# A change to a kernel

A Trainium2 kernel in raw Bass. Each change is traced through the code before it is run; then its result is given, and at the end why.

## The inputs

From the reference program:

~~~python
D_MODEL = 1024
BATCH = 1
SEQ = 128
DEPTH = 2
DEC_BATCH = 1
DEC_SEQ = 256
PAST_LEN = 128
GRID_W = 64
MOD_CHUNKS = 6
EPS = 1e-6
POOL_WIDTH = D_MODEL // 2
POOL_GROUPS = 4
POOL_GROUP_W = POOL_WIDTH // POOL_GROUPS
POOL_WINDOWS = (2, 4, 8, 16)
N_Q_HEADS = 8
N_KV_HEADS = 2
GQA_GROUP = N_Q_HEADS // N_KV_HEADS
HEAD_DIM = 64
ATTN_WIDTH = N_Q_HEADS * HEAD_DIM
KV_WIDTH = N_KV_HEADS * HEAD_DIM
WINDOW = 128
BLOCK = 128
ROPE_BASE = 10000.0
ATTN_SCALE = HEAD_DIM ** -0.5
SSD_HEADS = 16
SSD_HEADDIM = 64
SSD_INNER = SSD_HEADS * SSD_HEADDIM
SSD_GROUPS = 2
HEADS_PER_GROUP = SSD_HEADS // SSD_GROUPS
D_STATE = 128
CONV_W = 5
CHUNK = 128
CONV_CH = SSD_INNER + 2 * SSD_GROUPS * D_STATE
N_BRANCH = 3
D_FF = 4 * D_MODEL
IN_SIZES = (POOL_WIDTH, ATTN_WIDTH, KV_WIDTH, KV_WIDTH, SSD_INNER, CONV_CH, 2 * SSD_HEADS, N_BRANCH * D_MODEL)
IN_COLS = sum(IN_SIZES)
kernel_name = "hybrid_pool_swa_ssd_prefix_dit_step"
~~~

The reference program's inputs, by name, type and shape:

~~~text
x_prompt: float32 [1, 128, 1024]
x_sample: float32 [1, 256, 1024]
cache_k: float32 [1, 2, 128, 2, 64]
cache_v: float32 [1, 2, 128, 2, 64]
state_ssd: float32 [1, 2, 2, 16, 64, 128]
c: float32 [1, 1024]
c_ctx: float32 [1024]
w_mod: float32 [2, 1024, 6144]
b_mod: float32 [2, 6144]
norm1_g: float32 [2, 1024]
norm2_g: float32 [2, 1024]
w_in: float32 [2, 1024, 6944]
pool_w: float32 [2, 4, 128, 128]
pool_scale: float32 [2, 512]
w_pool_o: float32 [2, 512, 1024]
q_norm_g: float32 [2, 64]
k_norm_g: float32 [2, 64]
attn_sink: float32 [2, 8]
w_attn_o: float32 [2, 512, 1024]
conv_w: float32 [2, 5, 1536]
conv_b: float32 [2, 1536]
dt_bias: float32 [2, 2, 16]
a_log: float32 [2, 2, 16]
d_skip: float32 [2, 16]
ssd_norm_g: float32 [2, 1024]
w_ssd_o: float32 [2, 1024, 1024]
w_out: float32 [2, 1024, 1024]
w_mlp1: float32 [2, 1024, 4096]
w_mlp2: float32 [2, 4096, 1024]
~~~

## The kernel

This version passes the check below. Parts that the changes do not touch are left out, as marked.

~~~python
from contextlib import ExitStack
import numpy as np
import concourse.bass as bass
from concourse import mybir
F32 = mybir.dt.float32
F32R = mybir.dt.float32r
ALU = mybir.AluOpType
ACT = mybir.ActivationFunctionType
AX_X = mybir.AxisListType.X
P = 128
D = 1024
KT = D // P
# ... lines 13 to 15 left out
T = CTX + LAT
# ... lines 17 to 38 left out
PPW = 8 + CTX + 8 + LAT + 8
SEG = ((0, CTX), (CTX, T))
STEPS_OF = {"mod1": 1, "mod2": 1, "kvd": 3, "q": 3, "z": 3}
POOL_FILL = (("gpa", 4), ("gpb", 4), ("poa", 2), ("pob", 2))
SSD_FILL = (("gaa", 4), ("aoa", 2), ("gab", 4), ("aob", 2), ("gsa", 4))
# ... lines 44 to 52 left out
def unit_order():
    def run(l, name, n, first=0):
        return [(l, name, i) for i in range(first, first + n)]
    out = []
    for l in range(DEPTH):
# ... lines 58 to 61 left out
        fill = [u for name, n in POOL_FILL + SSD_FILL for u in run(l, name, n)]
        out.append(fill[0])
        for i in range(12):
            out.append(fill[i + 1])
            out += [(0, "mod2", n) for n in FIRST_MOD2.get(("round", i), ()) if l == 0]
        out += fill[13:]
# ... lines 68 to 87 left out
def tile_banks():
# ... lines 89 to 97 left out
    for l, name, i in ORDER:
# ... lines 99 to 119 left out
        fill = [(name, i) for name, n in POOL_FILL for i in range(n)]
        if (name, i) in fill and 0 <= fill.index((name, i)) - MIX_ROUND - 1 < 4:
            claim((l, "pmix", fill.index((name, i)) - MIX_ROUND - 1), free)
# ... lines 123 to 170 left out
def backbone_step(nc, consts, x_prompt, x_sample, cache_k, cache_v, state_ssd, c, c_ctx, w_mod, b_mod, norm1_g,
# ... lines 172 to 194 left out
    with ExitStack() as ctx:
# ... lines 196 to 209 left out
        (ahi_all, ahi), (alo_all, alo) = rows_of("ahi"), rows_of("alo")
        bhi_all, blo_low = sb("bhi", [P, KT, T], F32R), sb("blo", [P, 4, T], F32R)
        bhi, blo = [bhi_all[:, k, :] for k in range(KT)], [blo_low[:, k, :] for k in range(4)]
        gate2_blo = [sb_two_types(f"gate2_{k}", f"blo{k}", [P, T]) for k in range(4, 8)]
        gate2 = [g[:] for g, _ in gate2_blo]
        blo += [lo[:] for _, lo in gate2_blo]
# ... lines 216 to 238 left out
        bank = [ctx.enter_context(nc.psum_tensor(f"bank{i}", [P, 512], F32)) for i in range(4)]
# ... lines 240 to 308 left out
        modrow_ready, modcol_done, modc_ready = sem("modrow_ready"), sem("modcol_done"), sem("modc_ready")
# ... lines 310 to 317 left out
        pT_done, pT_ready, pv_done, attn_hi, attn_ready = (sem("pT_done"), sem("pT_ready"), sem("pv_done"),
                                                           sem("attn_hi"), sem("attn_ready"))
# ... lines 320 to 381 left out
        def _(sp):
# ... lines 383 to 394 left out
            def wide(l, name, i, w, k0, c0):
                issue(l, name, i, w[k0:k0 + 256, c0:c0 + 512], 512)
            def tall(l, name, i, w, k0, c0):
                issue(l, name, i, w[k0:k0 + 512, c0:c0 + 256], 256)
# ... lines 399 to 497 left out
                    for name, i in later[0:MOD_GAP]:
                        mod(l + 1, name, i)
                for j in range(64):
                    q, b, kh = j // 16, (j % 8) // 2, j % 2
                    if j % 16 < 8:
                        tall(l, "mlp", j, w_m1_r, l * D + kh * 512, q * 1024 + b * 256)
                    else:
                        tall(l, "mlp", j, w_m2_r, l * DFF + q * 1024 + kh * 512, b * 256)
                    for n in NEXT_MOD.get(j, ()) if later else ():
                        mod(l + 1, *later[n])
            sp.wait_ge(state_out, DEPTH * 64)
            sp.wait_ge(kv_out, DEPTH * 32)
            for b in range(4):
                cols = slice(b * 256, b * 256 + 256)
                sp.wait_ge(out_staged, 2 * b + 2)
                sp.dma_start(y_prompt.rearrange("b s d -> (b s) d")[:, cols], xbuf[:, 0, cols]).then_inc(out_stored, 16)
                sp.dma_start(y_sample.rearrange("b (t s) d -> s (b t) d", s=P)[:, :, cols], xbuf[:, 1:3, cols])\
                    .then_inc(out_stored, 16)
            sp.wait_ge(out_stored, 128)
        @block.tensor
        def _(pe):
            pe.wait_ge(const_loaded, 48)
            nc.tensor.transpose(aux[:, 0:16], crow, ident[0:16, 0:16]).then_inc(ctrans, 1)
            pe.wait_ge(x_loaded, 32)
            for k in range(KT):
                if k >= 4:
                    pe.wait_ge(x_mlp, k - 3)
                for t in range(TT):
                    last = nc.tensor.transpose(bank[k % 4][:, tm_cols(t)], xbuf[:, t, tm_cols(k)], ident)
                last.then_inc(xtrans, 1)
            pe.wait_ge(x_mlp, KT)
            pe.wait_ge(csil_ready, 1)
            pe.wait_ge(c4_ready, 2)
            pe.wait_ge(tri_ready, 3)
            for l in range(DEPTH):
                def claim(tile):
                    b, before = BANKS[tile]
                    if before is not None:
                        signal, value = freed(before)
                        pe.wait_ge(signal, value)
                    return bank[b]
# ... lines 539 to 545 stand in the diff
                        dst = (claim(tile) if first else bank[BANKS[tile][0]])[:, 0:cols]
                        for k in range(4):
                            nc.tensor.matmul(dst, uh[:, k, tm_cols(m)], hi[k0 + k], start=first and k == 0, stop=False)
# ... lines 549 to 554 stand in the diff
                    for t in range(TT):
                        tile = (l, name, 3 * (i // 4) + t)
                        dst = (claim(tile) if kq == 0 else bank[BANKS[tile][0]])[:, 0:cols]
                        for k in range(2):
                            a = 2 * kq + k
                            nc.tensor.matmul(dst, ahi[a][:, tm_cols(t)], uh[:, k, :], start=kq == 0 and k == 0, stop=False)
                            nc.tensor.matmul(dst, alo[a][:, tm_cols(t)], uh[:, k, :], start=False, stop=False)
                            ins = nc.tensor.matmul(dst, ahi[a][:, tm_cols(t)], ul[:, k, :], start=False, stop=kq == 3 and k == 1)
                        ins.then_inc(gemm_step, 1)
                def gemm_mod(of, name, i):
                    n, kq = i // 4, i % 4
                    u = UNIT[of, name, i]
                    pe.wait_ge(raw_loaded[u % RAW], LOADS[u])
                    if of:
                        dst = seg_ps[:, name == "mod2", :]
                    else:
                        dst = (claim((of, name, 0)) if i == 0 else bank[BANKS[of, name, 0][0]])[:]
                    w = raw[u % RAW].rearrange("p (k n) -> p k n", k=2)
                    for k in range(2):
                        a = 60 * (2 * kq + k) + 28 - 4 * n
                        at = 32 * ((2 * kq + k) % 4)
                        ins = nc.tensor.matmul(dst[at:at + 32, :], c4[:, a:a + 32], w[:, k, :], start=i < 2,
                                               stop=i >= (14 if name == "mod1" else 30), skip_group_check=True)
                    ins.then_inc(gemm_step, 1)
                def mod_columns(of, part):
                    n, at = ((4, 384), (8, 416))[part]
                    pe.wait_ge(modrow_ready, of * 2 + part + 1)
                    for j in range(4):
                        ins = nc.tensor.matmul(aux[:, at + 2 * n * j:at + 2 * n * (j + 1)], modrow[:, tm_cols(j)],
                                               comb[:, 0:2 * n], start=True, stop=True, skip_group_check=True)
                    ins.then_inc(modcol_done, 1)
                def row_transposes(of):
                    pe.wait_ge(column_loaded, (of + 1) * 7 * 16)
                    nc.tensor.transpose(aux[:, 0:100], rows_a[:], ident[0:100, 0:100])
                    nc.tensor.transpose(aux[:, 100:148], rows_b[:], ident[0:48, 0:48]).then_inc(ptrans, 1)
                def stats(of, norm, k_range):
                    summed = of or norm
                    for k in k_range:
                        if summed and k == SUMMED - 1:
                            pe.wait_ge(sq_summed, (of * 2 + norm) * (SUMMED - 1))
                        else:
# ... lines 596 to 598 left out
                if l == 0:
# ... lines 600 to 607 left out
                    mod_columns(0, 0)
# ... lines 609 to 619 left out
                if l:
                    mod_columns(l, 1)
# ... lines 622 to 629 left out
                def qk_transposes(tiles):
                    for n in tiles:
                        if n == 0:
                            pe.wait_ge(qkrot_ready, l + 1)
                            if l:
                                pe.wait_ge(modc_ready, l * 2 + 2)
# ... lines 636 to 643 left out
                for name, i in IN_ORDER:
                    gemm_cm(name, i, ahi, alo, 4 * (i % 2), i % 2 == 0, i % 2 == 1)
# ... lines 646 to 651 left out
                pairs = [(t, hp) for t in range(TT) for hp in range(4)]
                def scores(i):
                    t, hp = pairs[i]
                    a, b = (384, 512) if t == 0 else (0, 384)
                    if i >= 1:
                        pe.wait_ge(probs_exp, l * 24 + 2 * i)
                    for h in range(2):
                        part = slice(64 * h, 64 * h + 64)
                        ins = nc.tensor.matmul(seg_ps[:, h, 0:b - a], qT[part, hp, tm_cols(t)], kT[part, hp // 2, a:b],
                                               start=True, stop=t == 0)
                    if t:
                        at = P if t == 1 else 0
                        for h in range(2):
                            ins = nc.tensor.matmul(seg_ps[:, h, at:at + P], mask_r[:, 0, :], mask_r[:, t, :], start=False,
                                                   stop=True)
                    ins.then_inc(scores_ready, 1)
                def prob_transposes(i):
                    t, hp = pairs[i]
                    pe.wait_ge(probs_ready, l * 12 + i + 1)
                    if i >= 1:
                        pe.wait_ge(attn_ready, l * 12 + i)
                    for h in range(2):
                        for n in range(1 if t == 0 else 3):
                            ins = nc.tensor.transpose(y_ps[:, h, tm_cols(n)], prob[:, h, tm_cols(n)], ident)
                    ins.then_inc(pT_done, 1)
                def pv(i):
                    t, hp = pairs[i]
                    pe.wait_ge(pT_ready, l * 12 + i + 1)
                    vcol = slice(64 * (hp // 2), 64 * (hp // 2) + 64)
                    vals = [val[:, 0, vcol]] if t == 0 else [val[:, 1, vcol], val[:, 2, vcol], kvc[:, 1, vcol]]
                    for n, v in enumerate(vals):
                        for h in range(2):
                            ins = nc.tensor.matmul(ybank[64 * h:64 * h + 64, 384:512], v, probT[:, h, tm_cols(n)],
                                                   start=n == 0, stop=n == len(vals) - 1)
                    ins.then_inc(pv_done, 1)
                def pool_mix(g):
                    pe.wait_ge(pooled_ready, l * 4 + g + 1)
                    dst = claim((l, "pmix", g))
                    nc.tensor.matmul(dst[:, 0:CTX], pw[:, g, :], pu[:, g, 8:8 + CTX], start=True, stop=True,
                                     skip_group_check=True)
                    nc.tensor.matmul(dst[:, CTX:T], pw[:, g, :], pu[:, g, 16 + CTX:16 + T], start=True,
# ... lines 693 to 727 stand in the diff
                    ins = nc.tensor.matmul(seg_ps[:, i // 4, tm_cols(i % 4)], adt_slots[:, tm_cols(i)], tri[i % 2], start=True, stop=False,
                                           skip_group_check=True)
# ... lines 730 to 735 stand in the diff
                        nc.tensor.matmul(aux[:, at:at + 16], tri[e], adt[:, at:at + 16], start=True, stop=True,
                                         skip_group_check=True)
                ins = nc.tensor.matmul(aux[:, 96:192], ones, adt, start=True, stop=True, skip_group_check=True)
                ins.then_inc(cum_done, 1)
                def single(g, n):
                    if n or g:
                        pe.wait_ge(aux_free, (l * 2 + g) * 13 + n)
                def seg(g, i):
                    if i or g:
                        pe.wait_ge(seg_taken, (l * 2 + g) * 6 + i)
                    pe.wait_ge(spread_ready, (l * 2 + g) * 6 + i + 1)
                    for half in range(2):
                        part = slice(64 * g + 32 * half, 64 * g + 32 * half + 32)
                        ins = nc.tensor.matmul(seg_ps[:, half, :], acs_row[part, tm_cols(i)],
                                               spread[part, i % 2].rearrange("p h i -> p (h i)"), start=True, stop=True)
# ... lines 751 to 756 stand in the diff
                        ins = nc.tensor.matmul(ybank[:, h * 64:h * 64 + 64], ew[:, (g + t) % 2, h, :],
                                               xbuf[:, t, (g * HG + h) * 64:(g * HG + h) * 64 + 64], start=h == 0, stop=h == 7,
                                               skip_group_check=True)
                    ins.then_inc(ydiag_done, 1)
                for g in range(2):
                    def state_sum(n, t):
                        single(g, n)
                        pe.wait_ge(dtxd_ready, (l * 2 + g) * 4 + {3: 1, 4: 2, 5: 3, 7: 4}[n])
                        nc.tensor.matmul(aux, b_tm[:, t, tm_cols(g)], dtxd[:, {3: 0, 4: 1, 5: 0, 7: 1}[n], :],
                                         start=True, stop=True).then_inc(aux_done, 1)
                    def transposes4(n, src):
                        single(g, n)
                        for j in range(4):
                            ins = nc.tensor.transpose(aux[:, tm_cols(j)], src[:, tm_cols(j)], ident)
                        ins.then_inc(aux_done, 1)
                    def yoff(n, t, e, s):
                        single(g, n)
                        a, b = CV[t]
                        nc.tensor.matmul(aux, bc_cm[:, 2 + g, a:b], st[:, s, :], start=True, stop=True).then_inc(aux_done, 1)
                    slot = SSD_SLOTS[g]
                    fill(slot[0])
                    single(g, 0)
                    if g == 0:
                        pe.wait_ge(decay_ready, l + 1)
                    for t, (a, b) in enumerate(CV):
                        ins = nc.tensor.matmul(aux[:, tm_cols(t)], bc_cm[:, g, a:b], bc_cm[:, 2 + g, a:b], start=True, stop=True,
                                               skip_group_check=True)
                    ins.then_inc(aux_done, 1)
                    seg(g, 0)
                    pe.wait_ge(state_loaded, (l * 2 + g + 1) * 32)
                    transposes4(1, stage[:, 1])
                    seg(g, 1)
                    fill(slot[1])
                    transposes4(2, stage[:, 2])
                    seg(g, 2)
                    fill(slot[2])
                    ydiag(g, 0)
                    state_sum(3, 2)
                    seg(g, 3)
                    fill(slot[3])
                    state_sum(4, 1)
                    fill(slot[4])
# ... lines 799 to 805 left out
                    fill(slot[5])
# ... lines 807 to 809 left out
                    fill(slot[6])
# ... lines 811 to 813 left out
                    fill(slot[7])
# ... lines 815 to 818 left out
                for i in range(4):
                    gemm_cm("gsb", i, ahi, alo, 4 * (i % 2), i % 2 == 0, i % 2 == 1)
# ... lines 821 to 830 left out
                for b in range(4):
                    for kh in range(2):
                        if b == 0:
                            pe.wait_ge(ssd_ready, l * KT + 4 * kh + 4)
                        gemm_cm("so", 2 * b + kh, ahi, alo, 4 * kh, kh == 0, kh == 1)
                for b in range(4):
                    for kh in range(2):
                        if b == 0:
                            pe.wait_ge(m_ready, l * KT + 4 * kh + 4)
                        gemm_cm("wo", 2 * b + kh, bhi, blo, 4 * kh, kh == 0, kh == 1)
# ... lines 841 to 855 left out
                for q in range(4):
                    for j in range(16):
                        kh = j % 2
                        if j < 8:
                            if j < 2 and q == 0:
                                pe.wait_ge(h_ready, l * 2 * KT + KT + 4 * kh + 4)
                            gemm_cm("mlp", 16 * q + j, hx, lx, 4 * kh, kh == 0, kh == 1, T + 2)
                            if j == 0 and q == 0:
                                stats(l, 1, (6, 7))
                        else:
                            if j < 10:
                                pe.wait_ge(hid_ready, (l * 4 + q) * KT + 4 * kh + 4)
                            gemm_cm("mlp", 16 * q + j, bhi, blo, 4 * kh, kh == 0, kh == 1)
# ... lines 869 to 872 left out
                        if l + 1 < DEPTH and (q, j) == (1, 9):
                            mod_columns(l + 1, 0)
# ... lines 875 to 883 left out
        def _(act):
# ... lines 885 to 906 left out
            for l in range(DEPTH):
# ... lines 908 to 922 left out
                def h_rows(k_range):
                    for k in k_range:
# ... lines 925 to 933 left out
                        nc.scalar.copy(ahi[k][:, :], row).then_inc(h_hi, 1)
                def scaled_hi(k):
                    for v, (a, b) in enumerate(SEG):
                        ins = nc.scalar.activation(ahi[k][:, a:b], xT[:, k, a:b], ACT.Copy, scale=coefs[:, l, 1, k, v:v + 1])
# ... lines 938 to 1051 left out
                        pool_in(b)
                    if b < 5:
                        conv_out(b)
                    if b == 2:
                        kdup_rows()
                def prob_exp(i):
                    t = i // 4
                    n = P if t == 0 else 3 * P
                    act.wait_ge(nbias_ready, l * 12 + i + 1)
                    if i:
                        act.wait_ge(pT_done, l * 12 + i)
                    for h in range(2):
                        nc.scalar.activation(prob[:, h, 0:n], seg_ps[:, h, 0:n], ACT.Exp, bias=nbias[:, h:h + 1], scale=SCALE,
                                             accum_out=den[:, h:h + 1]).then_inc(probs_exp, 1)
                    act.wait_ge(sadd_ready, l * 12 + i + 1)
                    nc.scalar.activation(sexp, sadd, ACT.Exp).then_inc(sexp_ready, 1)
                def attn_round(i):
                    t, hp = i // 4, i % 4
                    act.wait_ge(pv_done, l * 12 + i + 1)
                    nc.scalar.copy(bhi[4 + hp][:, tm_cols(t)], ybank[:, 384:512]).then_inc(attn_hi, 1)
                def pool_round(g):
                    act.wait_ge(pmix_done, l * 4 + g + 1)
                    src = bank[BANKS[l, "pmix", g][0]]
                    nc.scalar.activation(bhi[g][:, :], src[:, 0:T], ACT.Copy, scale=pscol[:, g:g + 1]).then_inc(pmix_hi, 1)
                filler = [(name, i) for name, n in POOL_FILL + SSD_FILL for i in range(n)]
                filled = [0]
                def gate_rows(name, i):
                    for m in range(2):
                        tile = i - 1 + m
                        at = GATES[name] * 4 + tile
                        done(name, i, m)
                        if at < 8:
                            dst = merged[:, at, :]
                        elif name == "gsb":
                            dst = gate2[tile]
                        else:
                            dst = gate[tile]
                            if at >= 12:
                                act.wait_ge(gated_ready, l * 24 + at - 3)
                        if at == 8:
                            act.wait_ge(kv_out, (l + 1) * 32)
# ... lines 1093 to 1117 stand in the diff
                        mod_rows(0, 1)
                act.wait_ge(acsT_done, l + 1)
                done("pob", 1)
# ... lines 1121 to 1126 stand in the diff
                nc.scalar.activation(etot, aux[:, 96:192], ACT.Exp).then_inc(acs_ready, 1)
                act.wait_ge(rem_ready, l + 1)
                nc.scalar.activation(wdec, dtm, ACT.Exp).then_inc(decay_ready, 1)
                def seg_copy(g, t):
                    act.wait_ge(seg_done, (l * 2 + g) * 6 + 2 * t + 1)
                    n = g * 3 + t
                    if n >= 2:
                        act.wait_ge(ydiag_done, l * 6 + n - 1)
                    nc.scalar.copy(ew[:, (g + t) % 2].rearrange("p h i -> p (h i)"), seg_ps[:].rearrange("p b n -> p (b n)"))\
                        .then_inc(seg_taken, 1)
                def seg_exp(g, t):
                    act.wait_ge(seg_taken, (l * 2 + g) * 6 + 2 * t + 2)
                    rows = ew[:, (g + t) % 2].rearrange("p h i -> p (h i)")
                    nc.scalar.activation(rows, rows, ACT.Exp).then_inc(exp_ready, 1)
                def evac(g, n, dst, signal):
                    act.wait_ge(aux_done, (l * 2 + g) * 13 + n + 1)
                    nc.scalar.copy(dst, aux).then_inc(signal, 1)
                    return signal
                for g in range(2):
                    def keep(n, dst, signal, value):
                        evac(g, n, dst, signal)
                        act.wait_ge(signal, value)
                        act.sem_inc(aux_free, 1)
                    slot = SSD_SLOTS[g]
                    fill(slot[0])
                    seg_copy(g, 0)
                    keep(1, st[:, 0, :], st_ready, (l * 2 + g) * 2 + 1)
                    seg_exp(g, 0)
                    fill(slot[1])
                    keep(2, st[:, 1, :], st_ready, (l * 2 + g) * 2 + 2)
                    seg_copy(g, 1)
                    fill(slot[2])
                    seg_exp(g, 1)
                    fill(slot[3])
                    fill(slot[4])
                    seg_copy(g, 2)
                    keep(5, stage[:, 0, :], stT_ready, (l * 2 + g) * 2 + 1)
                    keep(6, stage[:, 1, :], state_staged, (l * 2 + g) * 2 + 1)
                    keep(7, stage[:, 0, :], stT_ready, (l * 2 + g) * 2 + 2)
                    seg_exp(g, 2)
                    fill(slot[5])
                    keep(8, stage[:, 2, :], state_staged, (l * 2 + g) * 2 + 2)
                    fill(slot[6] + slot[7])
# ... lines 1170 to 1191 left out
                for k in range(KT):
                    act.wait_ge(ytrans, l * KT + k + 1)
                    spare = (seg_ps[:, 0, :], seg_ps[:, 1, :], ybank, aux)[k % 4]
                    nc.scalar.activation(ahi[k][:, :], spare[:, 0:T], ACT.Copy, scale=ssdcol[:, k:k + 1]).then_inc(ssd_hi, 1)
                for b in range(4):
                    ahead("so", 2 * b + 1)
                    for m in range(2):
                        act.wait_ge(merged_full, l * KT + 2 * b + m + 1)
                        nc.scalar.activation(bhi[2 * b + m][:, :], merged[:, 2 * b + m, :], ACT.Copy, scale=0.5).then_inc(m_hi, 1)
                act.wait_ge(modc_ready, l * 2 + 2)
# ... lines 1202 to 1215 left out
                for q in range(4):
                    for b in range(4):
# ... lines 1218 to 1220 left out
                        for m in range(2):
# ... lines 1222 to 1231 left out
                            nc.scalar.activation(bhi[k][:, :], row, ACT.Square).then_inc(hid_hi, 1)
# ... lines 1233 to 1244 left out
        def _(dve):
# ... lines 1246 to 1264 left out
            for l in range(DEPTH):
# ... lines 1266 to 1271 left out
                def norm_rows():
# ... lines 1273 to 1279 left out
                    if l == 0:
                        modulation(0, 0)
                    for k in range(KT):
                        dve.wait_ge(h_hi, l * 2 * KT + k + 1)
                        nc.vector.tensor_tensor(alo[k][:, :], tb[:, 1 + k % 3, 0:T], ahi[k][:, :].bitcast(F32), ALU.subtract)\
# ... lines 1285 to 1290 left out
                def scaled_lo(k):
                    dve.wait_ge(h_hi, (l * 2 + 1) * KT + k + 1)
                    for v, (a, b) in enumerate(SEG):
                        ins = nc.vector.scalar_tensor_tensor(alo[k][:, a:b], xT[:, k, a:b], coef[:, 1, k, v:v + 1],
                                                             ahi[k][:, a:b].bitcast(F32), ALU.mult, ALU.subtract)
                    ins.then_inc(h_ready, 1)
                def modulation(of, part):
                    n1, n2, bm = columns(of)[2], columns(of)[3], columns(of)[6]
                    a, b = ((0, 16), (16, 48))[part]
                    n, at = ((4, 384), (8, 416))[part]
                    dve.wait_ge(modcol_done, of * 2 + part + 1)
                    if part == 0:
                        dve.wait_ge(pcol_ready, of + 1)
                    nc.vector.tensor_tensor(modcs[:, of, a:b, :].rearrange("p (n j) v -> p n j v", j=4),
                                            aux[:, at:at + 8 * n].rearrange("p (j n v) -> p n j v", j=4, v=2),
                                            bm[:, a:b].rearrange("p (n j) -> p n j", j=4).unsqueeze(3)
                                            .to_broadcast([P, n, 4, 2]), ALU.add)\
                        .then_inc(modc_ready, 1)
                    dve.wait_ge(modc_ready, of * 2 + part + 1)
                    gain = (n1, n2)[part]
                    s = (8, 32)[part]
                    nc.vector.scalar_tensor_tensor(coefs[:, of, part], modcs[:, of, s:s + 8, :], 1.0,
                                                   gain.unsqueeze(2).to_broadcast([P, KT, 2]), ALU.add, ALU.mult)                        .then_inc(coef_ready, 1)
                    dve.wait_ge(coef_ready, of * 2 + part + 1)
# ... lines 1315 to 1406 left out
                if l:
                    modulation(l, 1)
# ... lines 1409 to 1426 left out
                def attn_rest(i):
                    t, hp = i // 4, i % 4
                    dve.wait_ge(attn_hi, l * 12 + i + 1)
                    nc.vector.tensor_tensor(blo[4 + hp][:, tm_cols(t)], ybank[:, 384:512], bhi[4 + hp][:, tm_cols(t)].bitcast(F32),
                                            ALU.subtract).then_inc(attn_ready, 1)
                def pooled(g):
                    dve.wait_ge(pwin_ready, l * 4 + g + 1)
                    a, b = 8, 16 + T
                    nc.vector.scalar_tensor_tensor(pu[:, g, a:b], pwin[:, g % 2, a:b], 1.0 / WINDOWS[g], pu[:, g, a:b],
                                                   ALU.mult, ALU.subtract).then_inc(pooled_ready, 1)
                def pool_rest(g):
                    dve.wait_ge(pmix_hi, l * 4 + g + 1)
                    nc.vector.scalar_tensor_tensor(blo[g][:, :], bank[BANKS[l, "pmix", g][0]][:, 0:T], pscol[:, g:g + 1],
                                                   bhi[g][:, :].bitcast(F32), ALU.mult, ALU.subtract).then_inc(pmix_ready, 1)
                filler = [(name, i) for name, n in POOL_FILL + SSD_FILL for i in range(n)]
                filled = [0]
                def gated(k, at, tile, dst, gates):
                    dve.wait_ge(gate_ready, l * 24 + at + 1)
                    nc.vector.scalar_tensor_tensor(dst, gates, 1.0, bank[BANKS[tile][0]][:, 0:T], ALU.add, ALU.mult)\
                        .then_inc(gated_ready, 1)
                def fill(n=1):
                    for _ in range(n):
                        name, i = filler[filled[0]]
                        filled[0] += 1
                        ahead(name, i)
                        if name not in GATED:
                            continue
                        half, attn = name[2] == "b", name[0] == "a"
                        for m in range(2):
                            k = 4 * half + 2 * i + m
                            at = 8 * attn + k
                            done(name, i, m)
                            gated(k, at, (l, name, 2 * i + m), mtmp if attn else merged[:, k, :], gate[k % 4] if attn else merged[:, k, :])
                            if attn:
                                dve.wait_ge(gated_ready, l * 24 + at + 1)
                                link(nc.vector.tensor_tensor(merged[:, k, :], merged[:, k, :], mtmp, ALU.add))
                for b in (2, 3, 4):
                    ahead("xbc", 2 * b + 1)
                    conv((2 * b, 2 * b + 1))
                    pooled(b - 2)
                ahead("xbc", 11)
                conv((10,))
                fill()
                head_max(0)
                for i in range(12):
                    head_norm(i)
                    if i < 7:
# ... lines 1474 to 1489 stand in the diff
                link(nc.vector.scalar_tensor_tensor(acs_row, acs_hi.bitcast(F32), hi_part, acs_part, ALU.mult, ALU.add))
# ... lines 1491 to 1496 stand in the diff
                nc.vector.tensor_tensor(wdec, wdec, dta, ALU.mult).then_inc(wdec_ready, 1)
                def pick(g, t):
                    dve.wait_ge(seg_taken, (l * 2 + g) * 6 + 2 * t + 1)
                    dve.wait_ge(seg_done, (l * 2 + g) * 6 + 2 * t + 2)
                    nc.vector.copy_predicated(ew[:, (g + t) % 2], backward.unsqueeze(1).to_broadcast([P, HG, P]),
                                              seg_ps[:].rearrange("p b (h i) -> p (b h) i", i=P)).then_inc(seg_taken, 1)
                def weigh(g, t):
                    dve.wait_ge(exp_ready, (l * 2 + g) * 3 + t + 1)
                    rows = ew[:, (g + t) % 2]
                    nc.vector.tensor_tensor(rows, rows, cbs[:, t, :].unsqueeze(1).to_broadcast([P, HG, P]), ALU.mult)\
                        .then_inc(w_ready, 1)
                def skip_columns(g):
                    diag = tb[:, 3, 0:T].rearrange("p (t n) -> p t n", t=TT)
                    link(nc.vector.tensor_tensor(diag, cbs[:], ident.unsqueeze(1).to_broadcast([P, TT, P]), ALU.mult))
                    link(nc.vector.tensor_reduce(cb_diag[:], diag, AX_X, ALU.add))
                    back = dta.rearrange("p (t e h) -> p t e h", t=TT, e=2)[:, :, 1, g * 8:g * 8 + 8]
                    link(nc.vector.tensor_tensor(skips[:, g], back, cb_diag[:].unsqueeze(2).to_broadcast([P, TT, HG]), ALU.mult))
                    nc.vector.tensor_tensor(skips[:, g], skips[:, g], dskip[:, g * 8:g * 8 + 8].unsqueeze(1)
                                            .to_broadcast([P, TT, HG]), ALU.add).then_inc(skip_ready, 1)
                def per_head(values, t, e, g):
                    a = t * 32 + e * 16 + g * 8
                    return values[:, a:a + 8].unsqueeze(2).to_broadcast([P, HG, HD])
                def heads(rows):
                    return rows.rearrange("p (h d) -> p h d", d=HD)
                def next_state(g, n, t, e, src, dst):
                    dve.wait_ge(st_ready, (l * 2 + g) * 2 + src + 1)
                    link(nc.vector.tensor_tensor(heads(st[:, dst, :]), heads(st[:, src, :]), per_head(etot, t, e, g), ALU.mult))
                    dve.wait_ge(aux_done, (l * 2 + g) * 13 + n + 1)
                    nc.vector.tensor_tensor(st[:, dst, :], st[:, dst, :], aux, ALU.add).then_inc(aux_free, 1)
                def y_diag(g, t):
                    cols = slice(g * 512, g * 512 + 512)
                    dve.wait_ge(xd_ready, (l * 2 + g) * 3 + t + 1)
                    dve.wait_ge(ydiag_done, (l * 2 + g) * 3 + t + 1)
                    dve.wait_ge(dtxd_ready, (l * 2 + g) * 4 + (4, 2, 1)[t])
                    nc.vector.tensor_tensor(xbuf[:, t, cols], dtx[:, (g + t) % 2, :], ybank, ALU.add).then_inc(y_free, 1)
                    dve.wait_ge(y_free, (l * 2 + g) * 3 + t + 1)
                def y_off(g, n, t, e):
                    cols = slice(g * 512, g * 512 + 512)
                    dve.wait_ge(aux_done, (l * 2 + g) * 13 + n + 1)
                    nc.vector.tensor_tensor(heads(ytmp), heads(aux), per_head(eac, t, e, g), ALU.mult).then_inc(aux_free, 1)
                    dve.wait_ge(aux_free, (l * 2 + g) * 13 + n + 1)
                    link(nc.vector.tensor_tensor(xbuf[:, t, cols], xbuf[:, t, cols], ytmp, ALU.add))
                for g in range(2):
                    slot = SSD_SLOTS[g]
                    fill(slot[0])
# ... lines 1542 to 1548 left out
                    fill(slot[1])
                    weigh(g, 0)
                    fill(slot[2])
# ... lines 1552 to 1554 left out
                    fill(slot[3])
                    next_state(g, 4, 1, 0, 0, 2)
                    y_diag(g, 0)
                    fill(slot[4])
                    y_diag(g, 1)
                    pick(g, 2)
                    fill(slot[5])
                    weigh(g, 2)
                    y_off(g, 9, 1, 0)
                    fill(slot[6])
# ... lines 1565 to 1567 left out
                    fill(slot[7])
                    y_off(g, 12, 2, 1)
                for n in range(2):
                    ahead("z", 4 * n + 3)
                    for t in range(TT):
                        cols = slice(n * 512, n * 512 + 512)
                        dve.wait_ge(zs_ready, l * 6 + 3 * n + t + 1)
                        nc.vector.tensor_tensor(xbuf[:, t, cols], xbuf[:, t, cols], dtx[:, (3 * n + t) % 2, :], ALU.mult)\
# ... lines 1576 to 1582 left out
                for k in range(KT):
                    dve.wait_ge(ssd_hi, l * KT + k + 1)
                    spare = (seg_ps[:, 0, :], seg_ps[:, 1, :], ybank, aux)[k % 4]
                    nc.vector.scalar_tensor_tensor(alo[k][:, :], spare[:, 0:T], ssdcol[:, k:k + 1], ahi[k][:, :].bitcast(F32),
                                                   ALU.mult, ALU.subtract).then_inc(ssd_ready, 1)
                for b in range(4):
                    ahead("so", 2 * b + 1)
                    for m in range(2):
# ... lines 1591 to 1596 left out
                        nc.vector.scalar_tensor_tensor(blo[k][:, :], merged[:, k, :], 0.5, bhi[k][:, :].bitcast(F32), ALU.mult,
# ... lines 1598 to 1619 left out
                for q in range(4):
                    for b in range(4):
# ... lines 1622 to 1630 left out
                        for m in range(2):
# ... lines 1632 to 1637 left out
                            nc.vector.tensor_tensor(blo[k][:, :], tb[:, m, 0:T], bhi[k][:, :].bitcast(F32), ALU.subtract)\
                                .then_inc(hid_ready, 1)
                    for b in range(4):
                        if l + 1 < DEPTH and (q, b) == (1, 2):
                            modulation(l + 1, 0)
# ... lines 1643 to 1648 left out
        def _(pool):
# ... lines 1650 to 1661 left out
            for l in range(DEPTH):
                for g in range(4):
# ... lines 1664 to 1668 left out
                    lo, hi, shift = 1, PPW, 1
                    for level in range(1, g + 1):
                        lo, hi = lo + shift, hi - shift
                        a, b = pwin[:, (level - 1) % 2, :], pwin[:, level % 2, :]
                        link(nc.gpsimd.tensor_tensor(b[:, lo:hi], a[:, lo - shift:hi - shift], a[:, lo + shift:hi + shift], ALU.add))
# ... lines 1674 to 1741 left out
~~~

## The check

Each version is built for the chip and then run in the instruction-level simulator with its race detector on. The run must end, and the outputs must be finite and agree with the reference within bounds. A version can fail by a data race, a semaphore race, a deadlock, NaN or inf, wrong values, a read of memory that it has not written, or a refusal by the build. The simulator fills memory that was never written with NaN and refuses most reads of bytes that still belong to an earlier tile. The race detector takes semaphore waits and drains, with what follows from them, as order. Queue order serves between TensorE's matmuls and transposes, except in the row-tile case below; on another engine it does not order a compute instruction's write after an earlier compute instruction's read, whatever the distance. It also counts as data races, when nothing orders them, two engines on one PSUM bank and 32-partition quadrant, reads included; two matmuls from different row tiles of one tiling mode into one bank and quadrant; and two Pool instructions in which different Q7 cores both read or both write the same 16 partitions, the cores being counted from each operand's start partition. A wait on an engine's compute instruction covers its earlier compute instructions. Most reads of SBUF or PSUM bytes last written under another tensor's name are refused, padding included.

## Change 1, to the kernel above

~~~diff
--- before.py
+++ after.py
@@ -539,7 +539,7 @@
                 def halves(u):
                     pe.wait_ge(lo_ready, SPLIT_AT[u] + 1)
                     return whi[:, SPLIT_AT[u] % WS, :], wlo[u % RAW]
-                def gemm_cm(name, i, hi, lo, k0, first, last, cols=T):
+                def gemm_cm(name, i, hi, lo, k0, first, last, cols=T, between=None):
                     uh, ul = (w.rearrange("p (k n) -> p k n", k=4) for w in halves(UNIT[l, name, i]))
                     for m in range(2):
                         tile = (l, name, 2 * i + m if first and last else i - i % 2 + m)
@@ -549,6 +549,8 @@
                             nc.tensor.matmul(dst, uh[:, k, tm_cols(m)], lo[k0 + k], start=False, stop=False)
                             ins = nc.tensor.matmul(dst, ul[:, k, tm_cols(m)], hi[k0 + k], start=False, stop=last and k == 3)
                         ins.then_inc(gemm_step, 1)
+                        if m == 0 and between:
+                            between()
                 def gemm_tm(name, i, cols):
                     kq = i % 4
                     uh, ul = (w.rearrange("p (k n) -> p k n", k=2)[:, :, 0:cols] for w in halves(UNIT[l, name, i]))
@@ -693,35 +695,38 @@
                                      stop=True, skip_group_check=True).then_inc(pmix_done, 1)
                 fillers = [(name, i) for name, n in POOL_FILL + SSD_FILL for i in range(n)]
                 filled = [0]
-                def fill(n=1):
+                def fill(n=1, between=None):
                     for _ in range(n):
                         name, i = fillers[filled[0]]
                         filled[0] += 1
                         if name in GATES:
-                            gemm_cm(name, i, ahi, alo, 4 * (i % 2), i % 2 == 0, i % 2 == 1)
+                            gemm_cm(name, i, ahi, alo, 4 * (i % 2), i % 2 == 0, i % 2 == 1, between=between)
                             continue
                         if name == "poa" and i == 0:
                             pe.wait_ge(pmix_ready, l * 4 + 4)
                         if name == "aoa" and i == 0:
                             pe.wait_ge(attn_ready, l * 12 + 12)
-                        gemm_cm(name, i, bhi, blo, 4 if name[0] == "a" else 0, True, True)
+                        gemm_cm(name, i, bhi, blo, 4 if name[0] == "a" else 0, True, True, between=between)
+                def half_way(i):
+                    if i >= 1:
+                        pv(i - 1)
+                    if l == 0 and i == 11:
+                        mod_columns(0, 1)
+                    if i < 11:
+                        scores(i + 1)
                 pe.wait_ge(param_loaded, (l + 1) * 9 * 16)
                 fill()
                 pe.wait_ge(qkT_ready, l * 5 + 5)
                 pe.wait_ge(xtm_ready, l * 10 + 10)
                 scores(0)
                 for i in range(12):
-                    fill()
+                    fill(between=lambda: half_way(i))
+                    if i == 11:
+                        pe.wait_ge(modc_ready, l * 2 + 2)
                     prob_transposes(i)
-                    if i < 11:
-                        scores(i + 1)
                     first_mod2("round", i)
                     if 0 <= i - MIX_ROUND < 4:
                         pool_mix(i - MIX_ROUND)
-                    pv(i)
-                    if l == 0 and i == 9:
-                        mod_columns(0, 1)
-                pe.wait_ge(modc_ready, l * 2 + 2)
                 pe.wait_ge(adt_ready, l + 1)
                 pe.wait_ge(probs_exp, l * 24 + 24)
                 for i in range(6):
@@ -730,6 +735,7 @@
                     ins = nc.tensor.matmul(seg_ps[:, i // 4, tm_cols(i % 4)], log_slots[:, tm_cols(i)], ident, start=False, stop=True,
                                            skip_group_check=True)
                 ins.then_inc(acsT_done, 1)
+                pv(11)
                 for t in range(TT):
                     for e in range(2):
                         at = t * 32 + e * 16
@@ -751,6 +757,8 @@
                     ins.then_inc(seg_done, 1)
                 def ydiag(g, t):
                     pe.wait_ge(w_ready, (l * 2 + g) * 3 + t + 1)
+                    if t == 0 and g == 0:
+                        pe.wait_ge(attn_ready, l * 12 + 12)
                     if t or g:
                         pe.wait_ge(y_free, (l * 2 + g) * 3 + t)
                     for h in range(HG):
@@ -1093,25 +1101,26 @@
                             act.wait_ge(attn_ready, l * 12 + 12)
                         nc.scalar.activation(dst, bank[BANKS[l, name, tile][0]][:, 0:T], ACT.Tanh, scale=0.5)\
                             .then_inc(gate_ready, 1)
-                def fill(n=1):
+                def fill(n=1, between=None):
                     for _ in range(n):
                         name, i = filler[filled[0]]
                         filled[0] += 1
                         ahead(name, i)
+                        if between:
+                            between()
                         if name in GATES and i % 2 == 1:
                             gate_rows(name, i)
                 fill()
                 prob_exp(0)
                 for i in range(12):
                     n = 1 if i < 4 else 3
-                    fill()
+                    fill(between=(lambda: attn_round(i - 1)) if i else None)
                     act.wait_ge(pT_done, l * 12 + i + 1)
                     nc.scalar.copy(probT[:, :, 0:n * P], y_ps[:, :, 0:n * P]).then_inc(pT_ready, 1)
                     if i < 11:
                         prob_exp(i + 1)
                     if 0 <= i - MIX_ROUND < 4:
                         pool_round(i - MIX_ROUND)
-                    attn_round(i)
                     if i == 1:
                         conv_out(5)
                     if l == 0 and i == 7:
@@ -1121,6 +1130,7 @@
                 acsT = seg_ps[:].rearrange("p b n -> p (b n)")[:, 0:6 * P]
                 nc.scalar.copy(acs_hi, acsT).then_inc(acsT_ready, 1)
                 nc.scalar.activation(acs_part, acsT, ACT.Copy, scale=full_part).then_inc(acsT_ready, 1)
+                attn_round(11)
                 act.wait_ge(cum_done, l + 1)
                 nc.scalar.copy(acs, aux[:, 0:96]).then_inc(acs_ready, 1)
                 nc.scalar.activation(eac, aux[:, 0:96], ACT.Exp).then_inc(acs_ready, 1)
@@ -1474,16 +1484,17 @@
                         fill()
                     if i < 11:
                         head_max(i + 1)
+                    if l == 0 and i == 11:
+                        modulation(0, 1)
+                    if i:
+                        attn_rest(i - 1)
                     if 0 <= i - MIX_ROUND < 4:
                         pool_rest(i - MIX_ROUND)
-                    attn_rest(i)
                     if i == 0:
                         conv((11,))
                         pooled(3)
                     if i >= 7:
                         fill()
-                    if l == 0 and i == 10:
-                        modulation(0, 1)
                     if i == 10:
                         slot_columns()
                 dve.wait_ge(acsT_ready, l * 2 + 2)
@@ -1491,6 +1502,7 @@
                 nc.vector.tensor_scalar(acs_hi, acs_row.bitcast(F32), keep_col, unit_col, ALU.mult, ALU.add).then_inc(rows_ready, 1)
                 dve.wait_ge(rows_ready, l * 2 + 1)
                 nc.vector.tensor_scalar(acs_row, acs_row.bitcast(F32), keep_row, unit_row, ALU.mult, ALU.add).then_inc(rows_ready, 1)
+                attn_rest(11)
                 dve.wait_ge(acs_ready, l * 3 + 3)
                 nc.vector.tensor_tensor(dtm, aux[:, 96:192], acs, ALU.subtract).then_inc(rem_ready, 1)
                 dve.wait_ge(decay_ready, l + 1)
~~~

### Trace

1. The hunks, in order.
- `gemm_cm` gains `between`, called after the `m == 0` group.
- TensorE `fill` passes it on; `half_way(i)` issues `pv(i - 1)`, `mod_columns(0, 1)` at i = 11, `scores(i + 1)`; `modc_ready` wait moves before `prob_transposes(11)`.
- `pv(11)` moves after `acsT_done`.
- `ydiag(0, 0)` gains a wait on `attn_ready` l*12+12.
- ScalarE `fill` runs `attn_round(i - 1)` after `ahead`; `attn_round(11)` follows the `acsT` copies.
- VectorE: `modulation(0, 1)` at i = 11, `attn_rest(i - 1)`, `attn_rest(11)` after `rows_ready`.
- Touched, among others: `ybank`, `y_ps`, `seg_ps`, `aux`, `probT`, `prob`, `bhi/blo[4..7]`; `scores_ready`, `pT_done`, `pT_ready`, `pv_done`, `attn_hi`, `attn_ready`, `probs_exp`, `modcol_done`, `modc_ready`.

2. Filler numbering. The list begins gpa0-3 (0-3), gpb0-3 (4-7), poa0-1 (8, 9), pob0-1 (10, 11), gaa0-3 (12-15), aoa0-1 (16, 17). TensorE and ScalarE take filler i+1 in round i, so round 11 takes gaa0. aoa0, which waits `attn_ready` 12, falls in the SSD slots, after `pv(11)`, `attn_round(11)` and `attn_rest(11)` in their streams. Counts stay 12 per layer for `pv_done`, `attn_hi`, `attn_ready`.

3. `scores(i + 1)` now precedes `prob_transposes(i)`. It waits `probs_exp` l*24 + 2(i+1): 2 for i = 0, 22 for i = 10. `prob_exp(i)` raises it to 2i+2, waiting `nbias_ready` i+1 and `pT_done` i. `pT_done` i comes from `prob_transposes(i - 1)`, earlier on TensorE. The `seg_ps` overwrite is covered by that wait. The `prob` overwrite in `prob_exp(i + 1)` is covered by `act.wait_ge(pT_done, l * 12 + i)` with its argument i+1.

4. Is `probT` overwritten while `pv(i - 1)` reads it? ScalarE round i: `attn_round(i - 1)` waits `pv_done` i, then the copy into `probT`. For i = 0 of layer 1, `attn_round(11)` of layer 0 waited `pv_done` 12. `pv(i - 1)` itself waits `pT_ready` i. Both directions carry a wait.

5. `prob_transposes(i)` keeps `pe.wait_ge(attn_ready, l * 12 + i)`. It still waits for `attn_rest(i - 1)`, but its `pv(i - 1)` is now issued only half a fill earlier. Chain for i = 1: `pv(0)` raises `pv_done` 1; ScalarE round 1 passes `ahead`, `attn_round(0)` raises `attn_hi` 1; VectorE round 1 runs `head_norm(1)`, `fill()`, `head_max(2)`, then `attn_rest(0)` raises `attn_ready` 1. Can `head_max(2)` start? It needs `scores(2)`, issued in `half_way(1)`, before `prob_transposes(1)`. `scores(2)` needs `probs_exp` 4 from `prob_exp(1)` in ScalarE round 0, needing `pT_done` 1 and `nbias_ready` 2 from `head_max(1)` in VectorE round 0. All earlier, so this loop opens. The same holds at i = 6 and i = 10; at i = 11 there is no `head_max`.

6. `ybank[:, 384:512]`: `pv(i)` in round i+1 follows `prob_transposes(i)`, which waited `attn_ready` i, so `attn_round(i - 1)` and `attn_rest(i - 1)` have read the previous result. `pv(11)` likewise follows `attn_ready` 11. `ydiag(0, 0)` writes `ybank[:, 448:512]` at h = 7; the new wait on `attn_ready` 12 closes it.

7. Bank sharing between `y_ps` and `ybank`. The old wait on `attn_ready` before the transposes suggests that `y_ps` overlaps `ybank`, the transposes using columns 0:384. The definitions are left out. Taking the overlap: the transposes of round i wait for both readers of `pv(i - 1)`; the ScalarE copy of `y_ps` waits `pT_done` i+1, so it follows `attn_rest(i - 1)`; `pv(i)` waits `pT_ready` i+1, after that copy; `attn_round(i)` waits `pv_done`; `attn_rest(i)` waits `attn_hi`. The Trainium skill, PSUM — Partial Sum Buffer, says two engines may not touch one bank and quadrant at once, reads included. Every pair here is linked by a semaphore. Transposes of round i also overwrite `y_ps` after copy i-1: `pv(i - 1)` waited `pT_ready` i just before.

8. `mod_columns(0, 1)` writes `aux[:, 416:480]` (n = 8, four blocks of 16) in `half_way(11)`, waiting `modrow_ready` 2. ScalarE's `mod_rows(0, 1)` stays in the loop under a condition that is partly left out; the old code needed it by TensorE round 9, so it comes at an earlier round than 11. The mod2 matmuls it depends on keep their rounds. VectorE round 11: `head_norm(11)`, `modulation(0, 1)` waits `modcol_done` 2, raises `modc_ready` 2, then `attn_rest(10)`. TensorE waits `modc_ready` 2, then `probs_ready` 12 and `attn_ready` 11; all are produced by VectorE instructions that need only `half_way(11)` and earlier work. For l = 1 the value 4 was reached in `qk_transposes`. The cumulative matmuls into `aux[:, 0:192]` follow that wait, so the read of `aux` by `modulation` is over. `slot_columns()` at round 10 now precedes `modulation(0, 1)`; its body is left out.

9. Do the `ahead` and `done` waits form a cycle? They are left out; they bear on weight splitting and `gemm_step`. ScalarE `ahead` for filler i+1 precedes `attn_round(i - 1)`; `pv(i - 1)` needs the first half of filler i+1, whose `lo_ready` was produced ahead of it. VectorE rounds 0-6 take filler i+1 before `head_max`; `done(name, i, m)` applies only to gated fillers 8-11, taken after `attn_rest(i - 1)` at rounds 7-10, and TensorE finishes filler i+1 before `prob_transposes(i)`. The second half of pob0 may `claim` a bank freed by VectorE's gating of an earlier filler, run in an earlier VectorE round, whose predecessors need only earlier TensorE rounds. `poa0` in round 7 waits `pmix_ready` 4; `pool_rest` now follows `attn_rest(i - 1)`, which depends on TensorE work up to `half_way(i)`.

10. Accumulation across `between`. The gemm tiles sit in `bank[0..3]`; `pv` writes `ybank`, `scores` writes `seg_ps`, `mod_columns` writes `aux`. A `start=True` there clears bits only in its own bank, so open groups of gate fillers are intact. `seg_ps` as mod target for layer 1 is used away from these rounds. The lambda in each loop runs within the same trip, so i is current.

11. The tail. TensorE: `adt_ready`, `probs_exp` 24, `acsT` matmuls, `pv(11)` (`pT_ready` 12 from ScalarE round 11), cumulative sums. ScalarE: `acsT_done`, two copies, `attn_round(11)`, `cum_done`. VectorE: `acsT_ready` 2, rows, `attn_rest(11)`, `acs_ready`. Each wait is met by an instruction earlier in the producer's stream. `act.wait_ge(attn_ready, l * 12 + 12)` in `gate_rows` belongs to gaa tiles; gaa0 has i % 2 == 0, so the first such call is gaa1, after `attn_round(11)`. `seg(0, 0)` needs `spread_ready`, from left-out code behind `rows_ready`, unaffected by the insertion.

12. Weighing. No printed pair of accesses lacks a wait, and the traced cycles open. The riskiest new access is `pv(i - 1)` writing `ybank` mid-fill beside the `y_ps` readers; `pe.wait_ge(pT_ready, l * 12 + i + 1)` and the `attn_ready` wait in `prob_transposes` close it. The residual risk is a deadlock through the unseen `ahead`, `claim` or `mod_rows` conditions, or a row-tile conflict now that `scores` has new neighbours. The forecast is a pass.

Verdict before the run: it passes the check (chance of passing: 69 in 100).

### Result

The version passed the check. It also gave the right result on a Trainium2 chip.

## Why change 1 passed

A near version deadlocked:

~~~text
DeadlockException: Deadlock detected!
simulate(): machine quiescent with 40 timeline(s) still parked — deadlock:
  core 0 I-10160: parked on SemWait { wait: SyncWait { sync_type: semaphore, id: 148, ant_name: Some("pT_done"), wait_mode: sem_ge_imm, wait_value: Some(3), wait_reg: None }, receive_overhead_ns: 8 }
  core 0 I-12637: parked on SemWait { wait: SyncWait { sync_type: semaphore, id: 161, ant_name: Some("pmix_hi"), wait_mode: sem_ge_imm, wait_value: Some(1), wait_reg: None }, receive_overhead_ns: 7 }
[cut]
~~~

From that version to this one:

~~~diff
--- before.py
+++ after.py
@@ -1485,10 +1485,10 @@
                     if i < 11:
                         head_max(i + 1)
-                    if 0 <= i - MIX_ROUND < 4:
-                        pool_rest(i - MIX_ROUND)
                     if l == 0 and i == 11:
                         modulation(0, 1)
                     if i:
                         attn_rest(i - 1)
+                    if 0 <= i - MIX_ROUND < 4:
+                        pool_rest(i - MIX_ROUND)
                     if i == 0:
                         conv((11,))
~~~

The risk is a wait cycle through VectorE's in-order stream. `prob_transposes(i)` keeps `pe.wait_ge(attn_ready, l * 12 + i)`, and after the change that count comes from `attn_rest(i - 1)` in VectorE's round i, not from round i-1. Nothing placed ahead of it in that round may depend on `prob_transposes(i)`.

`pool_rest` does. It waits on `pmix_hi` from ScalarE's `pool_round`, which stands behind `act.wait_ge(pT_done, l * 12 + i + 1)` and needs `pool_mix`, issued after `prob_transposes(i)`.

The near version ran `pool_rest` first. Its message shows I-12637 parked on `pmix_hi` 1, which is `pool_rest(0)` in layer 0, and I-10160 on `pT_done` 3, likely ScalarE's round 2 wait before the `probT` copy, implying `MIX_ROUND` = 2. TensorE's line is cut; it likely sat on `attn_ready` 2, owed by `attn_rest(1)` behind `pool_rest(0)`.

This version issues `attn_rest(1)` first: `attn_ready` 2, `pT_done` 3, `pool_mix(0)`, `pmix_hi` 1 follow in turn. Before the change, `pool_rest` ahead of `attn_rest(i)` was harmless because `attn_ready` i had been raised a round earlier.

The rule comes from the code: a wait blocks everything behind it on that engine, so it must not need a later increment of the same stream. The near version on a chip: not run.

The trace in hindsight. The forecast was right. Step 5 decided it by tracing the new source of `attn_ready` for `prob_transposes(i)`, but only i = 1 in full; round 2, where the near version stopped, was not run by hand. Step 9 noted that `pool_rest` follows `attn_rest(i - 1)` without seeing that this order prevents the cycle. Step 8 was wrong to call the condition on `mod_rows(0, 1)` partly left out, and step 12 was wrong to call it unseen: the diff prints `if l == 0 and i == 7:` directly above the call, so it runs in ScalarE's round 7, and only its body is left out. Step 7 guessed that `y_ps` overlaps `ybank`; steps 8, 9 and 11 rested on left-out lines (`mod_rows`, `ahead`, `done`, `freed`, `spread_ready`). The pass settles step 12's doubts about a deadlock through those lines and a row-tile conflict for these inputs. Step 12 ranked a PSUM access as riskiest, while the near failure lay in VectorE's order.

To carry over. When an increment is delayed into a later loop round while its wait keeps the same count, list every wait ahead of it in that round on the producing engine, conditional ones included, and check that none needs the instruction that is waiting.
